# A change to a kernel

A Trainium2 kernel in Tile. Each change is traced through the code before it is run; then its result is given, and at the end why.

## The inputs

From the reference program:

~~~python
D_MODEL = 1024
BATCH = 1
SEQ = 256
DEPTH = 1
MEM_LEN = 256
D_CONV = D_MODEL
CONV_KERNEL = 31
D_SHORT = D_MODEL
SHORT_KERNEL = 3
D_POOL = D_MODEL
POOL_WINDOWS = (2, 4, 8, 16)
N_POOL_GROUPS = 4
POOL_GROUP = D_POOL // N_POOL_GROUPS
N_BRANCHES = 3
D_IN_PROJ = 2 * D_CONV + 3 * D_SHORT + D_POOL + N_BRANCHES * D_MODEL
N_XHEADS = 4
XHEAD_DIM = D_MODEL // N_XHEADS
N_EXPERTS = 32
TOP_K = 4
D_EXPERT = D_MODEL
SWIGLU_LIMIT = 7.0
SWIGLU_ALPHA = 1.702
EXPERT_BLOCK = 128
DEEPNORM_ALPHA = float((2 * DEPTH) ** 0.25)
DEEPNORM_BETA = float((8 * DEPTH) ** -0.25)
LN_EPS = 1e-5
kernel_name = "hybrid_conv_pool_xattn_moe_deepnorm"
~~~

The reference program's inputs, by name, type and shape:

~~~text
x: float32 [1, 256, 1024]
mem: float32 [1, 256, 1024]
mem_ln_g: float32 [1024]
mem_ln_b: float32 [1024]
w_in: float32 [1, 1024, 9216]
b_in: float32 [1, 9216]
conv_a_w: float32 [1, 31, 1024]
conv_a_b: float32 [1, 1024]
ln_a_g: float32 [1, 1024]
ln_a_b: float32 [1, 1024]
w_a_out: float32 [1, 1024, 1024]
b_a_out: float32 [1, 1024]
conv_b_w: float32 [1, 3, 1024]
w_b_out: float32 [1, 1024, 1024]
pool_w: float32 [1, 4, 256, 256]
pool_scale: float32 [1, 1024]
w_mix_out: float32 [1, 1024, 1024]
ln1_g: float32 [1, 1024]
ln1_b: float32 [1, 1024]
w_xq: float32 [1, 1024, 1024]
w_xk: float32 [1, 1024, 1024]
w_xv: float32 [1, 1024, 1024]
w_xo: float32 [1, 1024, 1024]
ln2_g: float32 [1, 1024]
ln2_b: float32 [1, 1024]
router_w: float32 [1, 1024, 32]
router_b: float32 [1, 32]
w_gu: float32 [1, 32, 1024, 2048]
b_gu: float32 [1, 32, 2048]
w_down: float32 [1, 32, 1024, 1024]
b_down: float32 [1, 32, 1024]
ln3_g: float32 [1, 1024]
ln3_b: float32 [1, 1024]
~~~

## The kernel

This version passes the check below. Parts that the changes do not touch are left out, as marked.

~~~python
from contextlib import ExitStack
from collections import deque
import numpy as np
import concourse.bass as bass
import concourse.tile as tile
from concourse import mybir
from concourse.bass import ds
from concourse._compat import with_exitstack
FP = mybir.dt.float32
FR = mybir.dt.float32r
BF = mybir.dt.bfloat16
I32 = mybir.dt.int32
AF = mybir.ActivationFunctionType
OP = mybir.AluOpType
AX = mybir.AxisListType.X
PSUM = bass.MemoryType.PSUM
D = 1024
T = 256
NE = 32
TAPS = 31
CAP = 64
ALPHA = float(2.0 ** 0.25)
EPS = 1e-5
LIMIT = 7.0
SWISH = 1.702
WINS = (2, 4, 8, 16)
PC = {}
_n = 0
for _name, _w in (("b_in", 72), ("conv_a", 8 * TAPS), ("conv_a_b", 8), ("ln_a_g", 8), ("ln_a_b", 8),
                  ("b_a_out", 8), ("conv_b", 24), ("pool_scale", 8), ("inv", 64), ("mem_g", 8), ("mem_b", 8),
                  ("ln2_g", 8), ("ln2_b", 8), ("router", 256), ("router_b", 32), ("b_gu", 512), ("ln3", 16)):
    PC[_name] = _n
    _n += _w
NPAR = _n
NPAR1 = PC["router"]
NATIVE_IN = ()
POOL_AFTER = (3, 6)
def dense_order():
    o = []
    for i in range(8):
        o += [("in", i), ("in", 8 + i)]
    o += [("in", 40 + j) for j in range(8)]
    for i in range(8):
        o += [("in", 24 + i), ("in", 32 + i), ("in", 16 + i)]
        if i in POOL_AFTER:
            o.append(("pool", POOL_AFTER.index(i)))
    o += [("xv", (kp, 0)) for kp in range(4)]
    for i in range(8):
        o += [("b_out", i), ("in", 56 + i), ("in", 64 + i)]
    o += [("in", 48 + i) for i in range(8)]
    o += [("xk", i) for i in range(8)]
    o += [("a_out", i) for i in range(8)]
    o += [("mix", (kp, h)) for h in range(2) for kp in range(4)]
    o += [("xv", (kp, 1)) for kp in range(4)]
    o += [("xq", i) for i in range(8)]
    o += [("xo", (0, 0)), ("xo", (0, 1)), ("xo", (1, 0)), ("xo", (1, 1)),
          ("xo", (2, 0)), ("xo", (3, 0)), ("xo", (2, 1)), ("xo", (3, 1))]
    return o
ORDER = dense_order()
NU = len(ORDER)
NATIVE = {u for u, (k, a) in enumerate(ORDER) if k in ("xk", "xv") or (k == "in" and a in NATIVE_IN)}
RA, RE, RB = 5, 4, 13
UW = 2048
NR = RA + RE + RB
BIG = tuple(f"b{i}" for i in range(9))
SPLIT = [u for u in range(NU) if u not in NATIVE]
SLOT = {u: i % 3 for i, u in enumerate(SPLIT)}
S3, S2, S1 = (SLOT[u] for u in SPLIT[-3:])
RB_TAGS = BIG[:5] + (("raw0", "raw1"), ("raw2", f"whi{S3}"), (f"wlo{S3}", f"whi{S2}")) + BIG[5:7] + ("rb", BIG[8], BIG[7])
YS = f"wlo{S2}"
YN = (f"whi{S1}", f"wlo{S1}")
RB0 = (NU - 13, NU - 12)
RB1 = NU - 7
RB_AT = RB0 + tuple(range(RB1, NU))
RB_AT = RB_AT[:len(RB_AT) // 2 * 2]
NW = NE * 12
RE_AT = 106
RE_STEP = 2
RING_AT = tuple(range(28, 28 + 4 * 2 * RA, 4)) + tuple(range(RE_AT, RE_AT + RE_STEP * 2 * RE, RE_STEP))
SLACK = 4
AHEAD = 4
ASLACK = 0
EARLY_BG = True
MEM_AT = 8
class Paced:
    def __init__(self, engine, clock, key):
        self._e, self._c, self._k = engine, clock, key
    def __getattr__(self, name):
        f = getattr(self._e, name)
        def call(*args, **kw):
            o = kw.get("out", args[0] if args else None)
            n = 1
            for x in o.shape[1:]:
                n *= x
            if self._k == "pe":
                rate = n / 2400.0
                if name == "transpose":
                    t = rate * 2
                else:
                    t = rate if args[1].dtype == FR else 4 * rate
            elif self._k == "act":
                t = 0.2 + n / 1400.0
            else:
                src = kw.get("in_", args[1] if len(args) > 1 else None)
                if name in ("bn_stats", "tensor_reduce"):
                    n = 1
                    for x in src.shape[1:]:
                        n *= x
                fast = name in ("tensor_scalar", "tensor_copy")
                t = 0.13 + n * (0.00052 if fast else 0.00104)
            self._c[self._k] += t
            return f(*args, **kw)
        return call
@with_exitstack
def trunk(ctx, tc, xT, xn, mem, wd, wm, bdn, par, rows, out, upto=None):
    nc = tc.nc
    clock = {"pe": 6.0, "dve": 4.0, "act": 4.0, "step": 0, "hold": 0}
    POOL, SP = nc.gpsimd, nc.sync
    PE, DVE, ACT = (Paced(e, clock, k) for e, k in ((nc.tensor, "pe"), (nc.vector, "dve"), (nc.scalar, "act")))
    ctx.enter_context(tc.manual_schedule())
    perm = ctx.enter_context(tc.tile_pool(name="perm", bufs=1))
    ringA = ctx.enter_context(tc.tile_pool(name="ringA", bufs=1))
    dense = ExitStack()
    early = ExitStack()
    ep = early.enter_context(tc.tile_pool(name="early", bufs=1, side="right"))
    bp = ctx.enter_context(tc.tile_pool(name="big", bufs=1))
    big = {k: None for k in range(9)}
    wp = ctx.enter_context(tc.tile_pool(name="weights", bufs=1))
    dp = dense.enter_context(tc.tile_pool(name="dense", bufs=1))
    pp = dense.enter_context(tc.tile_pool(name="dpsum", bufs=1, space=PSUM))
    def slot(k, shape, dt, name):
        return bp.tile(shape, dt, name=name, tag=f"b{k}")
    raw, whi, wlo = {}, {}, {}
    LOOK = 2
    def load(u):
        raw[u] = wp.tile([128, D], FP, name="raw", tag=f"raw{u % 3}")
        SP.dma_start(out=raw[u], in_=wd[u])
    x_lo = slot(0, [128, 8, T], FR, "x_lo")
    aconv = slot(1, [128, 8, T], FP, "aconv")
    bu_hi = slot(2, [128, 8, T], FR, "bu_hi")
    K = slot(3, [128, 8, T], FP, "K")
    pool1 = slot(4, [128, 2, 4, T], FR, "pool1")
    x_hi = slot(5, [128, 8, T], FR, "x_hi")
    bu_lo = slot(6, [128, 8, T], FR, "bu_lo")
    pool0 = slot(7, [128, 2, 4, T], FR, "pool0")
    pooled = [pool0, pool1]
    memT = slot(8, [128, 8, T], FP, "memT")
    x_raw = ep.tile([128, 8, T], FP, name="x_raw", tag="x_raw")
    cprod = ep.tile([128, 8, T], FP, name="cprod")
    pieces = (slice(0, 2), slice(2, 5), slice(5, 8))
    SP.dma_start(out=x_raw[:, pieces[0]], in_=xT[:, pieces[0]])
    load(0)
    SP.dma_start(out=x_raw[:, pieces[1]], in_=xT[:, pieces[1]])
    SP.dma_start(out=x_raw[:, pieces[2]], in_=xT[:, pieces[2]])
    load(1)
    pt = perm.tile([128, NPAR], FP, name="par")
    SP.dma_start(out=pt[:, :NPAR1], in_=par[:, :NPAR1])
    load(2)
    memn = ep.tile([128, 2, D], FP, name="memn", tag="e1")
    def mem_load():
        SP.dma_start(out=memn, in_=mem.rearrange("(c p) d -> p c d", p=128))
    def pc(name, j, n=1):
        return pt[:, PC[name] + j:PC[name] + j + n]
    jp = dp.tile([128, 128], I32, name="jp", tag="z5")
    POOL.iota(jp, pattern=[[1, 128]], base=0, channel_multiplier=-1)
    ident = perm.tile([128, 128], FP, name="ident")
    DVE.tensor_scalar(ident, jp, 0.0, None, op0=OP.is_equal)
    ones = perm.tile([128, 128], FP, name="ones")
    DVE.memset(ones, 1.0 / D)
    dummy = perm.tile([128, 1], FP, name="dummy")
    eps = perm.tile([128, 1], FP, name="eps")
    DVE.memset(eps, EPS)
    onesb = perm.tile([128, 128], BF, name="onesb")
    DVE.memset(onesb, 1.0)
    below = perm.tile([128, 128], BF, name="below")
    DVE.tensor_scalar(below, jp, 0.0, None, op0=OP.is_gt)
    slots = perm.tile([128, CAP], FP, name="slots")
    POOL.iota(slots, pattern=[[1, CAP]], base=1, channel_multiplier=0, allow_small_or_imprecise_dtypes=True)
    def split(hi, lo, src):
        ACT.activation(hi, src, AF.Copy)
        DVE.tensor_tensor(lo, src, hi, op=OP.subtract)
    pend = []
    def split_late(hi, lo, src):
        pend.append(lambda: split(hi, lo, src))
    def run_pend():
        while pend:
            pend.pop(0)()
    def split_raw(u):
        if u in NATIVE:
            return
        whi[u] = wp.tile([128, D], FR, name="whi", tag=f"whi{SLOT[u]}")
        wlo[u] = wp.tile([128, D], FR, name="wlo", tag=f"wlo{SLOT[u]}")
        split(whi[u], wlo[u], raw[u])
    def tmp(name, dt=FP, w=T):
        return dp.tile([128, w], dt, name=name, tag="t1", bufs=6)
    def pd(name="pd"):
        return pp.tile([128, 512], FP, name=name, tag="pd", bufs=5)
    def ptile(name="pt"):
        return pp.tile([128, 512], FP, name=name, tag="pt", bufs=3)
    def mm_ch(u, hi, lo, rw):
        p = pd()[:, :T]
        if u in NATIVE:
            w = raw[u].rearrange("p (k c) -> p k c", k=8)
            for k in range(8):
                PE.matmul(p, w[:, k, :], rw[:, k, :], start=(k == 0), stop=(k == 7))
        else:
            h = whi[u].rearrange("p (k c) -> p k c", k=8)
            l = wlo[u].rearrange("p (k c) -> p k c", k=8)
            for k in range(8):
                PE.matmul(p, h[:, k, :], hi[:, k, :], start=(k == 0), stop=False)
# ... lines 211 to 213 left out
    def mm_tok(u, acc, hi, lo, rw, kp, first, last):
        for c in range(2):
            for k in range(2):
# ... lines 217 to 220 left out
                if u in NATIVE:
                    PE.matmul(acc[c], rw[:, kk, ts], raw[u][:, ws], start=s, stop=e)
                else:
                    PE.matmul(acc[c], hi[:, kk, ts], whi[u][:, ws], start=s, stop=False)
                    PE.matmul(acc[c], hi[:, kk, ts], wlo[u][:, ws], start=False, stop=False)
                    PE.matmul(acc[c], lo[:, kk, ts], whi[u][:, ws], start=False, stop=e)
    bg = deque()
    later = {}
    def run_bg(limit):
        while urgent and clock["dve"] < limit:
            urgent.popleft()()
        while clock["dve"] < limit and conv_step():
            pass
        while bg and clock["dve"] < limit and clock["step"] >= clock["hold"]:
            fn, hold = bg.popleft()
            fn()
            if hold:
                clock["hold"] = clock["step"] + hold
    def flush_bg():
        while conv_step():
            pass
        while bg:
            bg.popleft()[0]()
    def bgadd(fn, hold=0):
        bg.append((fn, hold))
    def at(key, fn):
        later.setdefault(key, []).append(fn)
    def ln_rows(pool, j, **kw):
        r = pool.tile([128, 2, D], FP, name=f"rows{j}", **kw)
        for a in range(2):
            POOL.dma_start(out=r[:, a, :], in_=rows[2 * j + a:2 * j + a + 1, :].to_broadcast([128, D]))
        return r
    def ln_tiles(n):
        st = perm.tile([128, 2, 2, 6], FP, name=f"st{n}", tag="ln_st")
        mv = perm.tile([128, 2, 2], FP, name=f"mv{n}", tag="ln_mv")
        rs = perm.tile([128, 3, 2], FP, name=f"rs{n}", tag="ln_rs")
        return st, mv, rs
    def ln_part(t, c, h, st):
        DVE.bn_stats(out=st[:, c, h, :], in_=t[:, c, h * 512:(h + 1) * 512])
    def ln_scale(c, st, mv, rs, shift):
        c0, c1 = (c, c + 1) if c is not None else (0, 2)
        for k in range(c0, c1):
            DVE.bn_aggr(out=mv[:, k, :], in_=st[:, k])
        ACT.activation(rs[:, 0, c0:c1], mv[:, c0:c1, 1], AF.Sqrt, bias=eps)
        DVE.reciprocal(rs[:, 1, c0:c1], rs[:, 0, c0:c1])
        if shift:
            DVE.scalar_tensor_tensor(rs[:, 2, c0:c1], mv[:, c0:c1, 0], -1.0, rs[:, 1, c0:c1],
                                     op0=OP.mult, op1=OP.mult)
    def ln_apply(o, t, c, mv, rs, g, b):
        DVE.scalar_tensor_tensor(t[:, c, :], t[:, c, :], mv[:, c, 0:1], g, op0=OP.subtract, op1=OP.mult)
        DVE.scalar_tensor_tensor(o[:, c, :], t[:, c, :], rs[:, 1, c:c + 1], b, op0=OP.mult, op1=OP.add)
    def ln_unit(o, t, c, mv, rs, act):
        if act:
            ACT.activation(o[:, c, :], t[:, c, :], AF.Identity, scale=rs[:, 1, c:c + 1], bias=rs[:, 2, c:c + 1])
        else:
            DVE.tensor_scalar(o[:, c, :], t[:, c, :], mv[:, c, 0:1], rs[:, 1, c:c + 1],
                              op0=OP.subtract, op1=OP.mult)
    def transposed(src, evac):
        for j in range(4):
            p = ptile("tr").rearrange("p (d t) -> p d t", d=2)
            for c in range(2):
                for d in range(2):
                    k = 2 * j + d
                    PE.transpose(p[:, d, c * 128:(c + 1) * 128], src[:, c, k * 128:(k + 1) * 128], ident)
            evac(j, p)
    def mem_norm(u):
        st, mv, rs = mem_ln = [perm.tile([128] + list(x.shape[1:]), FP, name=f"mem{i}")
                               for i, x in enumerate(ln_tiles(0))]
        def stats(c):
            for h in range(2):
                ln_part(memn, c, h, st)
            DVE.bn_aggr(out=mv[:, c, :], in_=st[:, c])
        def root():
            ACT.activation(rs[:, 0, :], mv[:, :, 1], AF.Sqrt, bias=eps)
        def scale():
            DVE.reciprocal(rs[:, 1, :], rs[:, 0, :])
            DVE.scalar_tensor_tensor(rs[:, 2, :], mv[:, :, 0], -1.0, rs[:, 1, :], op0=OP.mult, op1=OP.mult)
        def turn(j):
            p = ptile("tr").rearrange("p (d t) -> p d t", d=2)
            for c in range(2):
                for d in range(2):
                    k = 2 * j + d
                    PE.transpose(p[:, d, c * 128:(c + 1) * 128], memn[:, c, k * 128:(k + 1) * 128], ident)
            def ev():
                for d in range(2):
                    k = 2 * j + d
                    ACT.activation(memT[:, k, :], p[:, d, :], AF.Identity, scale=pc("mem_g", k), bias=pc("mem_b", k))
            at(("post", u + 12 + j), ev)
# ... lines 309 to 317 left out
    upad = [ep.tile([128, TAPS - 1 + T], FP, name=f"u{i}") for i in range(8)]
    for i in range(8):
        POOL.memset(upad[i][:, :TAPS - 1], 0.0)
    prods = {"n": 0}
    def conv_first(i):
        for j in (i, i + 1):
            ACT.activation(aconv[:, j, :], upad[j][:, 0:T], AF.Identity, bias=pc("conv_a_b", j),
                           scale=pc("conv_a", j * TAPS))
    def conv_prod(i, k):
        n = prods["n"]
        prods["n"] += 1
        if n == 0:
            prods["buf"] = [cprod, ep.tile([128, 8, T], FP, name="cprod", tag="x_raw")]
        n %= 8
        t = prods["buf"][n // 4][:, 2 * (n % 4):2 * (n % 4) + 2, :]
        for j in range(2):
            ACT.activation(t[:, j, :], upad[i + j][:, k:k + T], AF.Identity, scale=pc("conv_a", (i + j) * TAPS + k))
        prods[i, k] = t
    def conv_tap(i, k):
        if (i, k) in prods:
            a = aconv[:, i:i + 2, :]
            DVE.tensor_tensor(a, a, prods.pop((i, k)), op=OP.add)
            return
        for j in (i, i + 1):
            a = aconv[:, j, :]
            DVE.scalar_tensor_tensor(a, upad[j][:, k:k + T], pc("conv_a", j * TAPS + k), a, op0=OP.mult, op1=OP.add)
    ready, active, plan = deque(), deque(), deque()
    def conv_pair(i):
        ready.append((i, deque(range(TAPS))))
    def conv_plan():
        while len(active) < 2 and ready:
            active.append(ready.popleft())
        if active:
            i, ks = active.popleft()
            k = ks.popleft()
            if k == 0:
                conv_first(i)
            elif clock["act"] < clock["pe"] + ASLACK:
                conv_prod(i, k)
            plan.append((i, k))
            if ks:
                active.append((i, ks))
    def conv_step():
        while len(plan) <= AHEAD and (active or ready):
            conv_plan()
        if not plan:
            return False
        i, k = plan.popleft()
        if k:
            conv_tap(i, k)
        if k == TAPS - 1:
            conv_sum(i)
        return True
    an_hi = an_lo = None
    csum = {}
    def conv_sum(i):
        if i == 0:
            csum["s"] = upad[0][:, :T]
            DVE.tensor_tensor(csum["s"], aconv[:, 0], aconv[:, 1], op=OP.add)
        else:
            for j in range(2):
                DVE.tensor_tensor(csum["s"], csum["s"], aconv[:, i + j], op=OP.add)
    def ln_a():
# ... lines 381 to 384 left out
        box = {}
        def red(src):
            box["p"] = ptile("mean")[:, :T]
            PE.matmul(box["p"], ones, src(), start=True, stop=True)
        def center():
            for h in range(2):
                s = slice(4 * h, 4 * h + 4)
                DVE.tensor_tensor(aconv[:, s], aconv[:, s], box["p"][:, None, :].to_broadcast([128, 4, T]),
                                  op=OP.subtract)
                ACT.activation(sq[:, s], aconv[:, s], AF.Square)
        def tree():
            DVE.tensor_tensor(sq[:, 0:2], sq[:, 0:2], sq[:, 2:4], op=OP.add)
            DVE.tensor_tensor(sq[:, 4:6], sq[:, 4:6], sq[:, 6:8], op=OP.add)
            DVE.tensor_tensor(sq[:, 0:2], sq[:, 0:2], sq[:, 4:6], op=OP.add)
            DVE.tensor_tensor(sq[:, 0], sq[:, 0], sq[:, 1], op=OP.add)
        def fin():
            std = tmp("std")
            ACT.activation(std, box["p"], AF.Sqrt, bias=eps)
            DVE.reciprocal(std, std)
            box["r"] = std
        def quarter(h):
            s = slice(2 * h, 2 * h + 2)
            DVE.tensor_tensor(aconv[:, s], aconv[:, s], box["r"][:, None, :].to_broadcast([128, 2, T]), op=OP.mult)
            for i in range(2 * h, 2 * h + 2):
                ACT.activation(sq[:, i, :], aconv[:, i, :], AF.Sigmoid, bias=pc("ln_a_b", i), scale=pc("ln_a_g", i))
                DVE.tensor_scalar(aconv[:, i, :], aconv[:, i, :], pc("ln_a_g", i), pc("ln_a_b", i),
                                  op0=OP.mult, op1=OP.add)
        def finish(h):
            s = slice(2 * h, 2 * h + 2)
            DVE.tensor_tensor(aconv[:, s], aconv[:, s], sq[:, s], op=OP.mult)
            split(an_hi[:, s], an_lo[:, s], aconv[:, s])
# ... lines 416 to 425 left out
    PADW = 16
    wpad = [dp.tile([128, 2, PADW + T], FP, name=f"wp{i}", tag=f"z{i}") for i in (0, 1, 2, 5)]
    for t in wpad:
        POOL.memset(t[:, :, :PADW], 0.0)
    m = None
    urgent = deque()
    def flush_urgent():
        while urgent:
            urgent.popleft()()
    def pool_in(c, p):
# ... lines 436 to 441 left out
        win = WINS[g]
        box = {"src": cur}
        def grow(k, n):
            src, dst = box["src"], wpad[1 + n % 2]
            DVE.tensor_tensor(dst[:, :, PADW:], src[:, :, PADW:], src[:, :, PADW - k:PADW - k + T], op=OP.add)
            box["src"] = dst
        def fin():
            src = box["src"]
            pf = box["pf"] = dp.tile([128, 2, T], FP, name="pf", tag="z4")
            DVE.scalar_tensor_tensor(pf, src[:, :, PADW:], 1.0 / win, cur[:, :, PADW:], op0=OP.mult, op1=OP.subtract)
            inv = pc("inv", g * 16, win)
            DVE.tensor_tensor(pf[:, :, :win], src[:, :, PADW:PADW + win],
                              inv[:, None, :].to_broadcast([128, 2, win]), op=OP.mult)
            DVE.tensor_tensor(pf[:, :, :win], pf[:, :, :win], cur[:, :, PADW:PADW + win], op=OP.subtract)
        def out():
            l = (g % 2) * 2
            split(pooled[g // 2][:, 0, l:l + 2], pooled[g // 2][:, 1, l:l + 2], box["pf"])
        k, n = 1, 0
        while k < win:
            urgent.append(lambda k=k, n=n: grow(k, n))
            k, n = 2 * k, n + 1
        urgent.append(fin)
        urgent.append(out)
    def mm_pool(u, h):
        flush_urgent()
        wh = whi[u].rearrange("p (j k c) -> p j k c", j=4, k=2)
        wl = wlo[u].rearrange("p (j k c) -> p j k c", j=4, k=2)
        for j in range(4):
            p = pd()[:, :T]
# ... lines 471 to 477 left out
    cpt = dp.tile([128, 2, 2 + T], FP, name="cp", tag="z3")
    POOL.memset(cpt[:, :, :2], 0.0)
    hold = {}
    def ev_gate_c(i, p):
        t = tmp("gc")
        ACT.activation(t, p, AF.Identity, bias=pc("b_in", 24 + i))
        hold["gc"] = t
    def ev_v(i, p):
        cv = cpt[:, i % 2, :]
        DVE.scalar_tensor_tensor(cv[:, 2:], p, pc("b_in", 32 + i), hold["gc"], op0=OP.add, op1=OP.mult)
        t = tmp("c3")
        w = lambda k: pc("conv_b", i * 3 + k)
        ACT.activation(t, cv[:, 0:T], AF.Identity, scale=w(0))
        DVE.scalar_tensor_tensor(t, cv[:, 1:1 + T], w(1), t, op0=OP.mult, op1=OP.add)
        DVE.scalar_tensor_tensor(t, cv[:, 2:2 + T], w(2), t, op0=OP.mult, op1=OP.add)
        hold["c3"] = t
    def ev_gate_b(i, p):
        t = tmp("bu")
        DVE.scalar_tensor_tensor(t, p, pc("b_in", 16 + i), hold["c3"], op0=OP.add, op1=OP.mult)
        split_late(bu_hi[:, i, :], bu_lo[:, i, :], t)
    state = {}
    def ev_q(i, p):
        h, j = divmod(i, 2)
        if j == 0:
            state["q", h] = dp.tile([128, 2, T], FP, name="q", tag=f"z{h % 2}")
        ACT.activation(state["q", h][:, j, :], p, AF.Copy, scale=1.0 / 16.0)
    def scores(h):
# ... lines 505 to 510 left out
        mx = dp.tile([128, 4], FP, name="mx", tag="mx", bufs=2)
        DVE.tensor_reduce(out=mx[:, 0:2], in_=sp, axis=AX, op=OP.max, negate=True)
        pr = dp.tile([128, 2, T], FP, name="pr", tag=f"z{2 + h % 2}")
        for c in range(2):
# ... lines 515 to 519 left out
    def prob_t(h):
        p = ptile("prT").rearrange("p (m t) -> p m t", m=2)
        for mc in range(2):
            for c in range(2):
                PE.transpose(p[:, mc, c * 128:(c + 1) * 128], state["pr", h][:, c, mc * 128:(mc + 1) * 128], ident)
        t = dp.tile([128, 2, T], FP, name="prTs", tag=f"z{4 + h % 2}")
        ACT.activation(t, p, AF.Copy)
        state["prT", h] = t
    def pv(h):
        t = state["prT", h]
        p = ptile("pv").rearrange("p (d t) -> p d t", d=2)
        for d in range(2):
            c0 = h * 256 + d * 128
            for mc in range(2):
                PE.matmul(p[:, d, :], state["V"][:, mc, c0:c0 + 128], t[:, mc, :], start=(mc == 0), stop=(mc == 1))
        split(state["o_hi"][:, 2 * h:2 * h + 2, :], state["o_lo"][:, 2 * h:2 * h + 2, :], p)
# ... lines 536 to 538 left out
    def router_fold():
        wb = tmp("wb").rearrange("p (k e) -> p k e", k=8)
        sh3 = [128, 8, NE]
        sw = tmp("sw")[:, :2 * NE].rearrange("p (a e) -> p a e", a=2)
        DVE.tensor_tensor(wb, rw, pc("ln2_b", 0, 8)[:, :, None].to_broadcast(sh3), op=OP.mult)
        DVE.tensor_tensor(rw, rw, pc("ln2_g", 0, 8)[:, :, None].to_broadcast(sh3), op=OP.mult)
        for a, src in enumerate((rw, wb)):
            DVE.tensor_reduce(out=sw[:, a, :], in_=src.rearrange("p k e -> p e k"), axis=AX, op=OP.add)
        state["sw"] = sw
    def router_sums():
        p = ptile("sw")[:, :2 * NE].rearrange("p (a e) -> p a e", a=2)
        PE.matmul(p, ones, state["sw"], start=True, stop=True)
        DVE.tensor_scalar(swg[:, 0, :], p[:, 0, :], float(D), None, op0=OP.mult)
        DVE.scalar_tensor_tensor(swg[:, 1, :], p[:, 1, :], float(D), pc("router_b", 0, NE), op0=OP.mult, op1=OP.add)
    def router_half(h):
# ... lines 554 to 557 left out
        for j in (2 * h, 2 * h + 1):
# ... lines 559 to 563 left out
            rT[j] = dp.tile([128, 2, T], FP, name="rT", tag=f"z{j}")
# ... lines 565 to 570 left out
    def residual(base, acc, h, c):
        s = slice(h * 512, (h + 1) * 512)
        DVE.scalar_tensor_tensor(base[:, c, s], base[:, c, s], ALPHA, acc[c], op0=OP.mult, op1=OP.add)
    ring = {}
    pools = {}
    def ring_load(n):
# ... lines 577 to 581 left out
        else:
            tag = RB_TAGS[k - RA - RE]
            pool = bp if tag in BIG else pools["rb"] if tag == "rb" else wp
        if pool is wp:
            whole = None
            half = [wp.tile([128, D], FP, name="ring", tag=t) for t in tag]
        else:
            whole = pool.tile([128, UW], FP, name="ring", tag=tag)
# ... lines 590 to 595 left out
    def sigm(p, arg, o):
        ACT.activation(o, p, AF.Sigmoid, bias=pc("b_in", arg))
        return o
# ... lines 599 to 644 left out
    def step(u):
        kind, arg = ORDER[u]
        clock["step"] = u
        if u + LOOK + 1 < NU:
            load(u + LOOK + 1)
        if u + LOOK < NU:
            split_raw(u + LOOK)
        run_pend()
        if kind in operand:
# ... lines 654 to 656 left out
            clock["dve"] = max(clock["dve"], clock["pe"])
            clock["act"] = max(clock["act"], clock["pe"])
            evac(u, kind, arg, p)
        elif kind == "pool":
# ... lines 661 to 666 left out
            if kind == "xv":
                if arg == (0, 0):
                    state["V"] = slot(4, [128, 2, D], FP, "V")
                mm_tok(u, acc, None, None, memT, kp, kp == 0, kp == 3)
                if kp == 3:
                    for c in range(2):
                        ACT.activation(state["V"][:, c, h * 512:(h + 1) * 512], acc[c], AF.Copy)
            else:
                hi, lo = (state["m_hi"], state["m_lo"]) if kind == "mix" else (state["o_hi"], state["o_lo"])
                mm_tok(u, acc, hi, lo, None, kp, kp == 0, kp == 3)
                if kp == 3:
                    if h == 0:
                        state["ln"] = ln_tiles(1 if kind == "mix" else 2)
                    for c in range(2):
                        residual(state["x1"], acc, h, c)
                    if kind == "mix" or h == 0:
                        for c in range(2):
                            ln_part(state["x1"], c, h, state["ln"][0])
        clock["dve"] = max(clock["dve"], clock["pe"] - 3.0)
        clock["act"] = max(clock["act"], clock["pe"] - 3.0)
        for f in later.pop(("post", u), []):
            f()
        run_bg(clock["pe"] + SLACK)
    first = {ka: u for u, ka in enumerate(ORDER)}
    mem_norm(MEM_AT)
    for h in range(4):
        u = first["xq", 2 * h + 1]
        at(("post", u + 1), lambda h=h: scores(h))
        at(("post", u + 3), lambda h=h: prob_t(h))
        at(("post", u + 4), lambda h=h: pv(h))
    def ln1_tail():
        x1, (st, mv, rs), r = state["x1"], state["ln"], state["rows1"]
        ln_scale(None, st, mv, rs, False)
        for c in range(2):
            ln_apply(x1, x1, c, mv, rs, r[:, 0, :], r[:, 1, :])
    def ln1_transpose():
        hi = slot(1, [128, 8, T], FR, "x1_hi")
        lo = slot(2, [128, 8, T], FR, "x1_lo")
        state["x1_hi"], state["x1_lo"] = hi, lo
        transposed(state["x1"], lambda j, p: split(hi[:, 2 * j:2 * j + 2, :], lo[:, 2 * j:2 * j + 2, :], p))
    at(("post", first["mix", (3, 1)]), ln1_tail)
    at(("post", first["mix", (1, 0)]), router_fold)
    at(("post", first["mix", (3, 0)]), router_sums)
    at(("post", first["xo", (2, 1)]), lambda: router_half(0))
    def rows2_scale():
        ACT.activation(state["rows2"], state["rows2"], AF.Copy, scale=ALPHA)
    at(("post", first["xq", 6]), rows2_scale)
    def preload(func):
        ACT.activation(dummy, eps, func)
    at(("post", first["xo", (3, 0)]), lambda: preload(AF.Sqrt))
    at(("post", first["xq", 0] - 1), ln1_transpose)
    for i, s in enumerate(pieces):
        split(x_hi[:, s], x_lo[:, s], x_raw[:, s])
        if i == 0:
            split_raw(0)
    split_raw(1)
    for u in range(NU):
        kind, arg = ORDER[u]
        if u in RING_AT:
            n, i = divmod(RING_AT.index(u), 2)
            if i == 0:
                halves = ring_load(n)[0]
            halves[i]()
        if u in RB_AT:
            n, i = divmod(RB_AT.index(u), 2)
            if i == 0:
                rb_halves = ring_load(RA + RE + n)[0]
            rb_halves[i]()
        if u == 12:
            SP.dma_start(out=pt[:, NPAR1:], in_=par[:, NPAR1:])
        if (kind, arg) == ("pool", 0):
            m = ep.tile([128, 8, T], FP, name="m", tag="e1")
        if (kind, arg) == ("in", 48):
            state["sa"] = slot(7, [128, 8, T], FP, "sa")
        if (kind, arg) == ("a_out", 0):
            flush_bg()
            state["m_hi"] = slot(2, [128, 8, T], FR, "m_hi")
            state["m_lo"] = slot(6, [128, 8, T], FR, "m_lo")
        if (kind, arg) == ("mix", (0, 0)):
            early.close()
            pools["re"] = ctx.enter_context(tc.tile_pool(name="ringE", bufs=1, side="right", reuse_waits="tile"))
            state["x1"] = slot(7, [128, 2, D], FP, "x1")
            POOL.dma_start(out=state["x1"], in_=xn.rearrange("(c p) d -> p c d", p=128))
            state["rows1"] = ln_rows(bp, 0, tag="b0")
        if (kind, arg) == ("xq", 0):
            state["rows2"] = ln_rows(bp, 1, tag="b8")
            state["o_hi"] = slot(5, [128, 8, T], FR, "o_hi")
            state["o_lo"] = slot(6, [128, 8, T], FR, "o_lo")
        step(u)
    x1, (st, mv, rs) = state["x1"], state["ln"]
    router_half(1)
    for c in range(2):
        DVE.bn_aggr(out=mv[:, c, :], in_=st[:, c])
    ACT.activation(rs[:, 0, :], mv[:, :, 1], AF.Sqrt, bias=eps)
    logits = state["lp"][:NE, :T]
    r2 = state["rows2"]
    dense.close()
    pools["rb"] = ctx.enter_context(tc.tile_pool(name="ringB", bufs=1, reuse_waits="tile"))
    mw = ctx.enter_context(tc.tile_pool(name="moew", bufs=1, reuse_waits="tile"))
    lgT = mw.tile([128, 512], FP, name="lgT", tag="hs")[:NE, :T]
    ACT.activation(lgT, logits, AF.Copy)
    mq = ctx.enter_context(tc.tile_pool(name="mpsum", bufs=1, space=PSUM, reuse_waits="tile"))
    def fetch(n):
        if n < NW and n not in ring:
            for f in ring_load(n)[1]:
                f()
    for n in range(RA + RE, NR - 1):
        fetch(n)
    yn = [wp.tile([128, D], FP, name="yn", tag=t) for t in YN]
    DVE.reciprocal(rs[:, 1, :], rs[:, 0, :])
    DVE.scalar_tensor_tensor(rs[:, 2, :], mv[:, :, 0], -1.0, rs[:, 1, :], op0=OP.mult, op1=OP.mult)
    lbase = spare[:, 1]
    for c in range(2):
        DVE.scalar_tensor_tensor(lbase[:, c, :], swg[:, 0, :], rs[:, 2, c:c + 1], swg[:, 1, :], op0=OP.mult, op1=OP.add)
    for c in range(2):
        ACT.activation(yn[c], x1[:, c, :], AF.Identity, scale=rs[:, 1, c:c + 1], bias=rs[:, 2, c:c + 1])
    def misc(name="mi"):
        return mq.tile([128, 512], FP, name=name, tag="mi")
    acc = [[mq.tile([128, 512], FP, name=f"acc{c}{h}") for h in range(2)] for c in range(2)]
    lq = misc("lg")
    for c in range(2):
        PE.transpose(lq[:, c * NE:(c + 1) * NE], lgT[:, c * 128:(c + 1) * 128], ident[:NE, :NE])
    sh = [128, 2, NE]
    def rt(name, dt=FP, shape=None):
        return mw.tile(shape or sh, dt, name=name)
    PADE = 16
    rtmp = mw.tile([128, 512], FP, name="rtmp", tag="act")
    w = 2 * (PADE + NE)
    eqp = [rtmp[:, i * w:(i + 1) * w].rearrange("p (c e) -> p c e", c=2) for i in range(3)]
    lg, gt, sel = (rtmp[:, 3 * w + i * 2 * NE:3 * w + (i + 1) * 2 * NE].rearrange("p (c e) -> p c e", c=2)
                   for i in range(3))
    for t in eqp:
        POOL.memset(t[:, :, :PADE], 0.0)
    for c in range(2):
        DVE.scalar_tensor_tensor(lg[:, c, :], lq[:, c * NE:(c + 1) * NE], rs[:, 1, c:c + 1], lbase[:, c, :],
                                 op0=OP.mult, op1=OP.add)
    m8 = rt("m8", shape=[128, 2, 8])
    for c in range(2):
        DVE.max(out=m8[:, c, :], in_=lg[:, c, :])
    v4 = m8[:, :, 3:4].to_broadcast(sh)
    eq = eqp[0][:, :, PADE:]
    DVE.tensor_tensor(eq, lg, v4, op=OP.is_equal)
    DVE.tensor_tensor(gt, lg, v4, op=OP.is_gt)
    ngm = rt("ngm", shape=[128, 2])
    left = rt("left", shape=[128, 2])
    between = [lambda: DVE.tensor_scalar(ngm, m8[:, :, 0], -1.0, None, op0=OP.mult),
               lambda: DVE.tensor_reduce(out=left, in_=gt, axis=AX, op=OP.add),
               lambda: None,
               lambda: DVE.tensor_scalar(left, left, -1.0, 4.0, op0=OP.mult, op1=OP.add), lambda: None]
    src, k, n = eqp[0], 1, 0
    while k < NE:
        dst = eqp[1 + n % 2]
        DVE.tensor_tensor(dst[:, :, PADE:], src[:, :, PADE:], src[:, :, PADE - k:PADE - k + NE], op=OP.add)
        between[n]()
        src, k, n = dst, 2 * k, n + 1
    ex = rt("ex")
    for c in range(2):
        ACT.activation(ex[:, c, :], lg[:, c, :], AF.Exp, bias=ngm[:, c:c + 1])
    preload(AF.Sigmoid)
    DVE.tensor_tensor(sel, src[:, :, PADE:], left[:, :, None].to_broadcast(sh), op=OP.is_le)
    DVE.tensor_tensor(sel, sel, eq, op=OP.mult)
    selb = rt("selb", BF)
    DVE.tensor_tensor(selb, sel, gt, op=OP.add)
    pq = misc("pos")
    PE.matmul(pq[:, 0:NE], below, selb[:, 0, :], start=True, stop=True)
    PE.matmul(pq[:, NE:2 * NE], onesb, selb[:, 0, :], start=True, stop=False)
    PE.matmul(pq[:, NE:2 * NE], below, selb[:, 1, :], start=False, stop=True)
    PE.matmul(pq[:, 2 * NE:3 * NE], onesb, selb[:, 0, :], start=True, stop=False)
    PE.matmul(pq[:, 2 * NE:3 * NE], onesb, selb[:, 1, :], start=False, stop=True)
    posm = rt("posm")
    DVE.scalar_tensor_tensor(posm, pq[:, :2 * NE].rearrange("p (c e) -> p c e", c=2), 1.0, selb,
                             op0=OP.add, op1=OP.mult)
    gates = rt("gates")
    cnt = rt("cnt", I32, [1, NE + 1])
    cmx = rt("cmx", FP, [1, NE])
    def finish_routing():
        DVE.tensor_tensor(ex, ex, selb, op=OP.mult)
        DVE.tensor_reduce(out=left, in_=ex, axis=AX, op=OP.add)
        DVE.reciprocal(left, left)
        DVE.tensor_tensor(gates, ex, left[:, :, None].to_broadcast(sh), op=OP.mult)
        DVE.tensor_copy(out=cnt[:, :NE], in_=cmx)
        DVE.tensor_reduce(out=cmx[:, 0:1], in_=cmx, axis=AX, op=OP.max)
        DVE.tensor_copy(out=cnt[:, NE:], in_=cmx[:, 0:1])
    def hpt():
        return mq.tile([128, 512], FP, name="hp", tag="hp", bufs=2)
    def ypt():
        return mq.tile([128, 512], FP, name="yp", tag="yp")
    def onehot(g):
        s4 = [128, 2, 2, CAP]
        G = mw.tile(s4, FP, name="G", tag="G")
        DVE.tensor_tensor(G, posm[:, :, 2 * g:2 * g + 2][:, :, :, None].to_broadcast(s4),
                          slots[:, None, None, :].to_broadcast(s4), op=OP.is_equal)
        xg = mw.tile([128, 8, 2 * CAP], FP, name="xg", tag="xg")
        return xg, G
    def gather(xg, G, p, k0, n, dve=(1, 3, 5, 7)):
        p = p.rearrange("p (d t) -> p d t", d=4)
        for k in range(k0, k0 + n):
            for c in range(2):
                PE.matmul(p[:, k % 4, :], yn[c][:, k * 128:(k + 1) * 128], G[:, c].rearrange("p a b -> p (a b)"),
                          start=(c == 0), stop=(c == 1))
        for k in range(k0, k0 + n):
            if k not in dve:
                ACT.activation(xg[:, k, :], p[:, k % 4, :], AF.Identity, scale=pc("ln2_g", k), bias=pc("ln2_b", k))
            else:
                DVE.tensor_scalar(xg[:, k, :], p[:, k % 4, :], pc("ln2_g", k), pc("ln2_b", k),
                                  op0=OP.mult, op1=OP.add)
    def spread(g, G):
        s4 = [128, 2, 2, CAP]
        Gg = mw.tile(s4, FP, name="Gg", tag="sg")
        DVE.tensor_tensor(Gg, G, gates[:, :, 2 * g:2 * g + 2][:, :, :, None].to_broadcast(s4), op=OP.mult)
        p = misc("gtp")[:, :T].rearrange("p (c t) -> p c t", c=2)
        for c in range(2):
            PE.transpose(p[:, c, :], Gg[:, c].rearrange("p a b -> p (a b)"), ident)
        GT = mw.tile([128, 2, 128], FP, name="GT", tag="GT")
        ACT.activation(GT, p, AF.Copy)
        return GT
    def up_part(hp, xs, w, ks):
        for v, kk in zip(w, ks):
            for h in range(2):
                PE.matmul(hp[64 * h:64 * h + 64, :], xs(kk), v[:, h * 512:(h + 1) * 512],
                          start=(kk == 0), stop=(kk == 7))
    def act_half(hs, bias, act, b):
        hT = misc("hT").rearrange("p (q h t) -> p q h t", q=4, h=2)
        for q in range(4):
            PE.transpose(hT[:, q].rearrange("p a b -> p (a b)"), hs[:, q * 128:(q + 1) * 128], ident)
        hb = mw.tile([128, 512], FP, name="hb", tag="hs").rearrange("p (q h t) -> p q h t", q=4, h=2)
        DVE.tensor_tensor(hb, hT, bias.rearrange("p (q h) -> p q h", h=2)[:, :, :, None]
                          .to_broadcast([128, 4, 2, CAP]), op=OP.add)
        sg = mw.tile([128, 4, CAP], FP, name="sg", tag="sg")
        DVE.tensor_scalar(hb[:, :, 0, :], hb[:, :, 0, :], LIMIT, None, op0=OP.min)
        ACT.activation(sg, hb[:, :, 0, :], AF.Sigmoid, scale=SWISH)
        DVE.tensor_scalar(hb[:, :, 1, :], hb[:, :, 1, :], LIMIT, -LIMIT, op0=OP.min, op1=OP.max)
        DVE.scalar_tensor_tensor(hb[:, :, 1, :], hb[:, :, 1, :], 1.0, hb[:, :, 0, :], op0=OP.add, op1=OP.mult)
        DVE.tensor_tensor(act[:, 4 * b:4 * b + 4, :], hb[:, :, 1, :], sg, op=OP.mult)
    def down(yp, act, w, fs):
        for v, f in zip(w, fs):
            for h in range(2):
                PE.matmul(yp[64 * h:64 * h + 64, :], act[:, f, :], v[:, h * 512:(h + 1) * 512],
                          start=(f == 0), stop=(f == 7))
    def evac_h(hp):
        hs = mw.tile([128, 512], FP, name="hs", tag="hs")
        ACT.activation(hs, hp, AF.Copy)
        return hs
    def evac_y(ys, yp, po):
        ACT.activation(ys[po:po + 64, 0:512], yp[0:64, :], AF.Copy)
        DVE.tensor_copy(out=ys[po:po + 64, 512:1024], in_=yp[64:128, :])
    def new_ys(name="ys"):
        return wp.tile([128, D], FP, name=name, tag=YS)
    def scatter(GTp, ys, rows_):
        for c in range(2):
            for h in range(2):
                PE.matmul(acc[c][h], GTp[:rows_, c, :], ys[:rows_, h * 512:(h + 1) * 512], start=False, stop=False)
    groups = {0: onehot(0)}
    DVE.tensor_copy(out=cmx, in_=pq[0:1, 2 * NE:3 * NE])
    bd = wp.tile([NE, D], FP, name="bd", tag=YS)
    POOL.dma_start(out=bd, in_=bdn)
    def residual_rows(c, eng):
        eng.tensor_tensor(x1[:, c, :], yn[c], r2[:, 0, :], op=OP.mult)
        eng.tensor_tensor(x1[:, c, :], x1[:, c, :], r2[:, 1, :], op=OP.add)
    def acc_residual(c):
        for h in range(2):
            PE.matmul(acc[c][h], ident, x1[:, c, h * 512:(h + 1) * 512], start=True, stop=False)
    def acc_bias():
        gp = misc("gT")
        for c in range(2):
            PE.transpose(gp[:NE, c * 128:(c + 1) * 128], gates[:, c, :], ident)
        gT = mw.tile([128, 512], FP, name="gT", tag="hs")[:NE, :T]
        ACT.activation(gT, gp[:NE, :T], AF.Copy)
        for c in range(2):
            for h in range(2):
                PE.matmul(acc[c][h], gT[:, c * 128:(c + 1) * 128], bd[:, h * 512:(h + 1) * 512],
                          start=False, stop=False)
    def overflow():
        kw = dict(min_val=0, max_val=T, skip_runtime_bounds_check_because="a count of tokens")
        top = nc.values_load(cnt[0:1, NE:NE + 1], **kw)
        wv = wm.rearrange("(e u) p c -> e u p c", u=12)
        bg = pt[:, PC["b_gu"]:PC["b_gu"] + 512].rearrange("p (e n) -> p e n", e=NE)
        with tc.If(top > CAP):
            with tc.For_i(0, NE, 1) as e:
                ce = nc.values_load(cnt[0:1, ds(e, 1)], **kw)
                for j in range(1, T // CAP):
                    with tc.If(ce > CAP * j):
                        over_block(e, j, wv, bg)
    def over_block(e, j, wv, bg):
        col = mw.tile([128, 20], FP, name="col", tag="col")
        DVE.tensor_scalar(col[:, 0:2], posm[:, :, ds(e, 1)].rearrange("p c e -> p (c e)"), float(-CAP * j), None,
                          op0=OP.add)
        DVE.tensor_copy(out=col[:, 2:4], in_=gates[:, :, ds(e, 1)].rearrange("p c e -> p (c e)"))
        DVE.tensor_copy(out=col[:, 4:20], in_=bg[:, ds(e, 1), :].rearrange("p e n -> p (e n)"))
        G = late(2)[:, :2 * CAP].rearrange("p (c t) -> p c t", c=2)
        s3 = [128, 2, CAP]
        DVE.tensor_tensor(G, col[:, 0:2][:, :, None].to_broadcast(s3), slots[:, None, :].to_broadcast(s3),
                          op=OP.is_equal)
        xo = mw.tile([128, 512], FP, name="xgo", tag="hs")
        xg = xo.rearrange("p (k t) -> p k t", k=8)
# ... lines 962 to 967 left out
        act = mw.tile([128, 8, CAP], FP, name="act", tag="act")
        def piece(u, k):
            w = late(k)[:, :D]
            SP.dma_start(out=w, in_=wv[ds(e, 1), u, :, k * 1024:(k + 1) * 1024].rearrange("e p c -> (e p) c"))
            return w
# ... lines 973 to 976 left out
        for b in range(2):
            act_half(evac_h(hps[b]), col[:, 4 + 8 * b:12 + 8 * b], act, b)
        yp = ypt()
        for f in range(8):
            down(yp, act, [piece(8 + f // 2, f % 2)], [f])
        Gg = mw.tile(s3, FP, name="Ggo", tag="sg")
        DVE.tensor_tensor(Gg, G, col[:, 2:4][:, :, None].to_broadcast(s3), op=OP.mult)
        p = misc("gto")
        for c in range(2):
            PE.transpose(p[:CAP, c * 128:(c + 1) * 128], Gg[:, c, :], ident)
        GT = mw.tile([CAP, 2, 128], FP, name="GTo", tag="hs")
# ... lines 988 to 991 left out
    def late(i, name="late"):
        return bp.tile([128, UW], FP, name=name, tag=RB_TAGS[(NW + i) % NR - RA - RE])
    todo = []
    ys = None
    for e in range(NE):
# ... lines 997 to 1006 left out
        act = mw.tile([128, 8, CAP], FP, name="act", tag="act")
        hp0, hp1 = hpt(), hpt()
        def up(hp, b, q):
            n = n0 + 4 * b + q
            up_part(hp, xs, ring[n], (2 * q, 2 * q + 1))
            fetch(n + NR)
        def dn(q):
            n = n0 + 8 + q
            down(yp, act, ring[n], (2 * q, 2 * q + 1))
            fetch(n + NR)
        if e == 0:
            banks = [ypt(), misc("xgp"), hp1]
            residual_rows(0, POOL)
            def first(k):
                gather(xg, G, banks[k % 3], k, 1, (3, 5, 7))
# ... lines 1022 to 1045 left out
        up(hp1, 1, 1)
        act_half(hs0, pc("b_gu", e * 16, 8), act, 0)
        up(hp1, 1, 2)
        up(hp1, 1, 3)
        hs1 = evac_h(hp1)
        yp = ypt()
        if e == NE - 1:
            act_half(hs1, pc("b_gu", e * 16 + 8, 8), act, 1)
            dn(0)
        else:
            dn(0)
            act_half(hs1, pc("b_gu", e * 16 + 8, 8), act, 1)
        dn(1)
        for f in todo:
            f()
        todo = []
        if i == 0:
            GT = spread(g, G)
# ... lines 1064 to 1067 left out
        if e == NE - 1:
            GTlo = mw.tile([128, 2, 2, CAP], FP, name="GTlo", tag="G").rearrange("p c a b -> p c (a b)")[:64]
# ... lines 1070 to 1077 left out
        if e == NE - 1:
            yl_ys = mw.tile([128, 512], FP, name="yl_ys", tag="hs")
# ... lines 1080 to 1090 left out
    for c in range(2):
# ... lines 1092 to 1096 left out
        for h in range(2):
# ... lines 1098 to 1102 left out
            else:
                ACT.activation(o, acc[c][h], AF.Identity, scale=rs[:, 1, c:c + 1], bias=rs[:, 2, c:c + 1])
                POOL.tensor_tensor(o, o, r3[:, 0, s], op=OP.mult)
                POOL.tensor_tensor(o, o, r3[:, 1, s], op=OP.add)
            stores[c, h] = lambda c=c, s=s, o=o: SP.dma_start(out=out[c * 128:(c + 1) * 128, s], in_=o)
    for k in ((1, 0), (0, 0), (1, 1), (0, 1)):
        stores[k]()
def col_units(w):
    n = w.shape[1] // 128
    return np.asarray(w).reshape(8, 128, n, 128).transpose(2, 1, 0, 3).reshape(n, 128, 1024)
def row_units(w):
    return {(kp, h): np.ascontiguousarray(
        w[kp * 256:(kp + 1) * 256, h * 512:(h + 1) * 512].reshape(2, 128, 512).transpose(1, 0, 2)).reshape(128, 1024)
        for kp in range(4) for h in range(2)}
def pack(i):
    f = {k: np.asarray(v) for k, v in i.items()}
    x, mem = f["x"][0], f["mem"][0]
    src = {"in": col_units(f["w_in"][0]), "xk": col_units(f["w_xk"][0]), "xq": col_units(f["w_xq"][0]),
           "b_out": col_units(f["w_b_out"][0]), "a_out": col_units(f["w_a_out"][0]),
           "mix": row_units(f["w_mix_out"][0]), "xv": row_units(f["w_xv"][0]), "xo": row_units(f["w_xo"][0])}
    pw = f["pool_w"][0]
    pu = []
    for h in range(2):
        t = [pw[(4 * h + j) // 2].reshape(2, 128, 2, 128)[:, :, j % 2, :].transpose(1, 0, 2) for j in range(4)]
        pu.append(np.stack(t, axis=1).reshape(128, 1024))
    src["pool"] = pu
    wd = np.stack([src[k][a] for k, a in ORDER])
    xT = np.ascontiguousarray(x.T.reshape(8, 128, T).transpose(1, 0, 2))
    gu = f["w_gu"][0].reshape(NE, 4, 2, 128, 2, 2, 512)
    gu = gu.transpose(0, 5, 1, 3, 2, 4, 6).reshape(NE, 8, 128, UW)
    dn = f["w_down"][0].reshape(NE, 4, 2, 128, 1024).transpose(0, 1, 3, 2, 4).reshape(NE, 4, 128, UW)
    wm = np.concatenate([gu, dn], axis=1).reshape(NE * 12, 128, UW)
    def col(v, n):
        return np.asarray(v).reshape(n, 128).T
    def chw(w, taps):
        return w.reshape(taps, 8, 128).transpose(2, 1, 0).reshape(128, 8 * taps)
# ... lines 1139 to 1141 left out
    par = np.concatenate([
# ... lines 1143 to 1148 left out
        f["b_gu"][0].reshape(NE, 2, 2, 4, 128).transpose(4, 0, 2, 3, 1).reshape(128, 512),
        col(f["ln3_g"][0], 8), col(f["ln3_b"][0], 8)], axis=1)
    rows = np.stack([f["ln1_g"][0], f["ln1_b"][0], f["ln2_g"][0], f["ln2_b"][0]])
    return [("xT", xT), ("xn", x), ("mem", mem), ("wd", wd), ("wm", wm), ("bdn", f["b_down"][0]),
            ("par", par), ("rows", rows)]
def kernel(**inputs):
# ... lines 1155 to 1158 left out
    for name, a in pack(inputs):
        a = np.ascontiguousarray(a)
        arrays[f"in_{name}"] = a
        args.append(nc.dram_tensor(f"in_{name}", a.shape, mybir.dt.from_np(a.dtype), kind="ExternalInput").ap())
    args.append(nc.dram_tensor("out_0", (T, D), FP, kind="ExternalOutput").ap())
# ... lines 1164 to 1168 left out
~~~

## The check

Each version is built for the chip and then run in the instruction-level simulator with its race detector on. The run must end, and the outputs must be finite and agree with the reference within bounds. A version can fail by a data race, a semaphore race, a deadlock, NaN or inf, wrong values, a read of memory that it has not written, or a refusal by the build. The simulator fills memory that was never written with NaN and refuses most reads of bytes that still belong to an earlier tile. Tile gives a tile its slot at its first write; tiles of one tag take their slots in the order in which the code first writes them, while other ready work may be reordered; a deadlock over slots is found when the kernel is built.

## Change 1, to the kernel above

~~~diff
--- before.py
+++ after.py
@@ -66,7 +66,8 @@
 SPLIT = [u for u in range(NU) if u not in NATIVE]
 SLOT = {u: i % 3 for i, u in enumerate(SPLIT)}
 S3, S2, S1 = (SLOT[u] for u in SPLIT[-3:])
-RB_TAGS = BIG[:5] + (("raw0", "raw1"), ("raw2", f"whi{S3}"), (f"wlo{S3}", f"whi{S2}")) + BIG[5:7] + ("rb", BIG[8], BIG[7])
+R3, R2, R1 = (f"raw{u % 3}" for u in range(NU - 3, NU))
+RB_TAGS = BIG[:5] + ((R3, R2), (R1, f"whi{S3}"), (f"wlo{S3}", f"whi{S2}")) + BIG[5:7] + ("rb", BIG[8], BIG[7])
 YS = f"wlo{S2}"
 YN = (f"whi{S1}", f"wlo{S1}")
 RB0 = (NU - 13, NU - 12)
@@ -789,44 +790,31 @@
     sh = [128, 2, NE]
     def rt(name, dt=FP, shape=None):
         return mw.tile(shape or sh, dt, name=name)
-    PADE = 16
-    rtmp = mw.tile([128, 512], FP, name="rtmp", tag="act")
-    w = 2 * (PADE + NE)
-    eqp = [rtmp[:, i * w:(i + 1) * w].rearrange("p (c e) -> p c e", c=2) for i in range(3)]
-    lg, gt, sel = (rtmp[:, 3 * w + i * 2 * NE:3 * w + (i + 1) * 2 * NE].rearrange("p (c e) -> p c e", c=2)
-                   for i in range(3))
-    for t in eqp:
-        POOL.memset(t[:, :, :PADE], 0.0)
+    ABSENT, CHOSEN = -3.0e38, 3.0e38
+    lgp = rt("lgp", shape=[128, 2, NE + 4])
+    rep = rt("rep", shape=[128, 2, NE + 4])
+    need = rt("need", shape=[128, 2, 8])
+    m8 = rt("m8", shape=[128, 2, 8])
+    POOL.memset(lgp[:, :, NE:], ABSENT)
+    POOL.memset(need[:, :, 4:], ABSENT)
+    lg = lgp[:, :, :NE]
     for c in range(2):
         DVE.scalar_tensor_tensor(lg[:, c, :], lq[:, c * NE:(c + 1) * NE], rs[:, 1, c:c + 1], lbase[:, c, :],
                                  op0=OP.mult, op1=OP.add)
-    m8 = rt("m8", shape=[128, 2, 8])
     for c in range(2):
         DVE.max(out=m8[:, c, :], in_=lg[:, c, :])
-    v4 = m8[:, :, 3:4].to_broadcast(sh)
-    eq = eqp[0][:, :, PADE:]
-    DVE.tensor_tensor(eq, lg, v4, op=OP.is_equal)
-    DVE.tensor_tensor(gt, lg, v4, op=OP.is_gt)
+    DVE.tensor_copy(out=need[:, :, :4], in_=m8[:, :, :4])
+    for c in range(2):
+        DVE.match_replace(rep[:, c, :], need[:, c, :], lgp[:, c, :], CHOSEN)
+    selb = rt("selb", BF)
+    DVE.tensor_scalar(selb, rep[:, :, :NE], CHOSEN, None, op0=OP.is_equal)
     ngm = rt("ngm", shape=[128, 2])
     left = rt("left", shape=[128, 2])
-    between = [lambda: DVE.tensor_scalar(ngm, m8[:, :, 0], -1.0, None, op0=OP.mult),
-               lambda: DVE.tensor_reduce(out=left, in_=gt, axis=AX, op=OP.add),
-               lambda: None,
-               lambda: DVE.tensor_scalar(left, left, -1.0, 4.0, op0=OP.mult, op1=OP.add), lambda: None]
-    src, k, n = eqp[0], 1, 0
-    while k < NE:
-        dst = eqp[1 + n % 2]
-        DVE.tensor_tensor(dst[:, :, PADE:], src[:, :, PADE:], src[:, :, PADE - k:PADE - k + NE], op=OP.add)
-        between[n]()
-        src, k, n = dst, 2 * k, n + 1
+    DVE.tensor_scalar(ngm, m8[:, :, 0], -1.0, None, op0=OP.mult)
     ex = rt("ex")
     for c in range(2):
         ACT.activation(ex[:, c, :], lg[:, c, :], AF.Exp, bias=ngm[:, c:c + 1])
     preload(AF.Sigmoid)
-    DVE.tensor_tensor(sel, src[:, :, PADE:], left[:, :, None].to_broadcast(sh), op=OP.is_le)
-    DVE.tensor_tensor(sel, sel, eq, op=OP.mult)
-    selb = rt("selb", BF)
-    DVE.tensor_tensor(selb, sel, gt, op=OP.add)
     pq = misc("pos")
     PE.matmul(pq[:, 0:NE], below, selb[:, 0, :], start=True, stop=True)
     PE.matmul(pq[:, NE:2 * NE], onesb, selb[:, 0, :], start=True, stop=False)
~~~

### Trace

1. The diff, in order.
 - Hunk 1: `R3, R2, R1` name the raw tags of the last three units. `RB_TAGS` entries 5 and 6 become `(R3, R2)` and `(R1, whi{S3})`; pool `wp`.
 - Hunk 2, removed: `rtmp` (pool `mw`, tag `act`, 2048 bytes per partition) with its views `eqp`, `lg`, `gt`, `sel`, the three POOL memsets, the prefix-sum loop, `between`, and the old `selb` expression.
 - Hunk 2, added: `mw` tiles `lgp` and `rep` [128,2,36], `need` [128,2,8]; two POOL memsets, a DVE copy, two `match_replace`, and one `tensor_scalar` giving `selb`. `m8` moves up; `ngm` is computed directly.

2. Tag arithmetic. `dense_order()` gives 16+8+24+2+4+24+8+8+8+8+4+8+8 = 130 units. Units 127, 128, 129 use raw1, raw2, raw0. So `R3="raw1"`, `R2="raw2"`, `R1="raw0"`. The three raw tags are still each used once across the two entries.

3. Could the new order block a slot? `RB_AT` is (117, 118, 123..128) after truncation to eight entries, so the in-step loads take entries 0 to 3, which are b0 to b3. Entries 5 and 6 are first reached by `for n in range(RA + RE, NR - 1): fetch(n)`, after the last `step(u)`. All `split_raw` reads of raw tiles are already issued by then. Entry 5 now waits on units 127 and 128 rather than 129 and 127, which is earlier. No cycle arises.

4. Does `late(i)` meet a tuple? `(NW + i) % NR` = 384 % 22 = 10, and 10 - 9 = 1, so i = 0, 1, 2 give entries 1, 2, 3, which are b1, b2, b3. Those are unchanged.

5. Initialisation. `lgp[:, :, NE:]` is written by POOL, and `lgp[:, :, :NE]` through `lg` by two DVE instructions, one per c. All 36 columns are written before `match_replace`. `need` columns 0..3 come from the `m8` copy, and 4..7 from the memset. `rep` is the full output of each c. `DVE.max` reads only the 32 real logits. Tile orders POOL's memset before the DVE reads.

6. Selection by hand. For one token, `need` holds four largest logits and four copies of -3.0e38. The four sentinels have four sentinel columns, 32 to 35, to match. With distinct logits, four logit entries become 3.0e38. With a tie at fourth place, one occurrence is meant to be replaced per listed value, as in the old lowest-index rule. Both constants are below the fp32 maximum, so no inf is made. `is_equal` compares the same fp32 rounding of 3.0e38 on both sides, so `selb` is exactly 0 or 1 in bf16.

7. Operand legality. `match_replace` has SBUF operands with 128 partitions: 36 outputs, 8 values, 36 inputs. The Trainium skill names MATCH_VALUE_LOAD + MATCH_REPLACE_8 as a two-instruction pair with one input each, so the quadrant hang rule is not met. `Paced` takes `args[0].shape` for the output and reads no operand dtype for DVE. The `tensor_scalar` form matches the existing one for `below`.

8. Lost names. Printed later code uses `selb`, `ex`, `left`, `lg`, and `ngm`. `left` is rewritten in `finish_routing` by `tensor_reduce` before it is read. No printed later line reads `eqp`, `gt`, or `sel`.

9. Space growth. Does removing `rtmp` return anything? No: `act = mw.tile([128, 8, CAP], FP, name="act", tag="act")` keeps that tag at 8*64*4 = 2048 bytes. The new tags cost 288 + 288 + 64 = 640 bytes per partition. `m8` was already there.

10. Is 640 bytes small here? At the expert phase these pools live together: `big` 9*8192 = 73728; `weights` 9 tags of 4096 = 36864; `ringA` five tiles of 8192 = 40960; `ringE` four = 32768; `ringB` one = 8192. The sum is 192512. The ring allocation lines are partly left out; the counts come from `RA`, `RE` and `UW`.

11. `perm`, padded to 32 bytes: `NPAR` = 1296 columns gives 5184; `ident` and `ones` 1024; `dummy` and `eps` 64; `onesb`, `below`, `slots` 768; `ln_st`, `ln_mv`, `ln_rs` 160; the three mem tiles 160. The sum is 7360. `spare` and `swg` are defined in left-out lines and counted as zero.

12. `mw` before the change: `hs` 2048, `act` 2048, `G` 1024, `xg` 4096, `sg` 1024, `GT` 1024, sum 11264. Then `m8` 64, `ngm` 32, `left` 32, `ex` 256, `selb` 128, `posm` 256, `gates` 256, `cnt` 160, `cmx` 128, `col` 96, sum 1408. Total 12672.

13. The old total is 192512 + 7360 + 12672 = 212544. The Trainium skill's SBUF page gives about 208 KiB usable on trn2 after the 16 KiB descriptor scratch, which is 212992. The passing version therefore has about 448 bytes left. The new total is 213184, over by 192. A separate `perm` tile for `spare` would only worsen the figure, and it cannot have been large in a version that built.

14. Can another pool give way? `dense.close()` and `early.close()` have already run, so `dp` and `ep` are not in the sum. `late` and `yn` reuse existing tags. Without padding of the tiny tiles the total would fall by about 196 bytes, landing near the limit itself, so the margin is thin.

15. Weighing. The routing logic, initialisation, ring order and operand forms close in steps 3 to 8. The only fault met is space: three new `mw` tags where the old scratch shared `act`, in a layout that already fills the partition to a few hundred bytes. The forecast is that the build finds no room for the `mw` pool. The doubt lies in the left-out allocation lines and the exact padding.

Verdict before the run: the build refuses it (chance of passing: 40 in 100).

### Result

The version was refused by the build.

~~~text
ValueError: Not enough space for pool "moew" with 13 kb per partition, max_allocated=0 in MemoryType.SB. There was 12.65625 kb per partition left
  Pool allocated at kernel.py:766
  line 1153, in kernel: trunk(tc, *args)
~~~

## Trying a fix

Steps 9, 12 and 13 found this fault. Step 12's 12672 plus step 9's 640 is 13312 bytes, the message's 13 kb for "moew"; the 12.65625 kb left is 12960, so 352 bytes must go. Views of one `act` scratch tile return all 640.

~~~diff
--- before.py
+++ after.py
@@ -792,7 +792,8 @@
         return mw.tile(shape or sh, dt, name=name)
     ABSENT, CHOSEN = -3.0e38, 3.0e38
-    lgp = rt("lgp", shape=[128, 2, NE + 4])
-    rep = rt("rep", shape=[128, 2, NE + 4])
-    need = rt("need", shape=[128, 2, 8])
+    rtmp = mw.tile([128, 512], FP, name="rtmp", tag="act")
+    w = 2 * (NE + 4)
+    lgp, rep = (rtmp[:, i * w:(i + 1) * w].rearrange("p (c e) -> p c e", c=2) for i in range(2))
+    need = rtmp[:, 2 * w:2 * w + 16].rearrange("p (c e) -> p c e", c=2)
     m8 = rt("m8", shape=[128, 2, 8])
     POOL.memset(lgp[:, :, NE:], ABSENT)
~~~

The pool returns to 12672 bytes, 288 below the room left. The views take 160 of 512 columns, do not overlap, and are written before they are read. Their last printed readers, `selb` and the `ex` activations, precede the first expert's `act`, so its wait for the slot closes no cycle. The remaining risk is `match_replace`, which the refusal kept from running: its argument order and its handling of repeated sentinels. Chance of passing: 86 in 100.

The patched version passed the check.

The run confirms the space repair, and `match_replace` and the new raw-tag order passed inside it; no run tested either alone. The patched version was not run on a chip. The patch cures the fault and keeps both hunks of the change. It gives up the separate slots: the first expert's `act` again waits for the last reads of `lgp` and `rep`, as it waited for the old `rtmp`.

## Why change 1 failed

The rule, that a pool must fit the space left in each partition, comes from the message. `rt(...)` gives each tile in `mw` a tag of its own, so each new tile adds its bytes to the pool. Before the change the scratch was protected by sharing the slot of tag `act`, whose bytes the pool holds anyway for the experts.

On a chip. The build refuses this version, so no program exists and nothing reaches a chip.

The trace in hindsight. Steps 9 to 13 decided it. The demand was exact; the space left was not. Step 13 says "about 448 bytes left" and "over by 192"; by the message the old margin was 288 and the excess 352. Step 13 implies 13120 bytes left, 160 too many. Steps 10 and 11 rested partly on left-out lines, with `spare` and `swg` "counted as zero"; what the 160 bytes are is not shown. Step 14's saving of 196 bytes recounts correctly, but the real excess would survive it. The refusal settles the doubt about space and padding. It does not test the routing, raw-tag or `match_replace` steps, though the patched version passed with all three kept.

To carry over. When scratch views of a tile that shares a tag are replaced by tiles with tags of their own, add the new bytes and count nothing as freed while another tile at least as large keeps that tag; then compare with the space left in the partition.
